# Opening of the kernel: order of filter and modulation work, and the loading of the filter bias and frequency columns

A Trainium2 kernel in raw Bass, reviewed for correctness before it was run.

## The reference

~~~python
import math
import jax, jax.numpy as jnp
from jax import lax
import numpy as np
D_MODEL = 1024
BATCH = 1
SEQ = 256
DEPTH = 2
GRID_W = 64
CTX_LEN = 256
EPS = 1e-6
N_MOD = 6
HEAD_DIM = 64
N_Q_HEADS = 8
N_KV_HEADS = 2
Q_PER_KV = N_Q_HEADS // N_KV_HEADS
WINDOW = 128
ATTN_BLOCK = 128
BAND = 3 * ATTN_BLOCK
ROPE_BASE = 10000.0
FNET_GROUPS = 4
FNET_GROUP_DIM = 128
FNET_WIDTH = FNET_GROUPS * FNET_GROUP_DIM
HYENA_WIDTH = 512
HYENA_ORDER = 2
SHORT_CONV = 3
FILTER_EMB = 33
FILTER_BANDS = (FILTER_EMB - 1) // 2
FILTER_HIDDEN = 64
DECAY_TARGET = 1e-2
FAST_DECAY_PCT = 0.3
SLOW_DECAY_PCT = 1.5
ATTN_WIDTH = N_Q_HEADS * HEAD_DIM
KV_WIDTH = N_KV_HEADS * HEAD_DIM
N_BRANCHES = 3
Q_OFF = 0
K_OFF = Q_OFF + ATTN_WIDTH
V_OFF = K_OFF + KV_WIDTH
F_OFF = V_OFF + KV_WIDTH
H_OFF = F_OFF + FNET_WIDTH
G_OFF = H_OFF + (HYENA_ORDER + 1) * HYENA_WIDTH
IN_WIDTH = G_OFF + N_BRANCHES * D_MODEL
N_EXPERTS = 16
N_GROUPS = 4
EXPERTS_PER_GROUP = N_EXPERTS // N_GROUPS
TOP_K = 2
EXPERT_FF = 1024
EXPERT_BLOCK = 128
kernel_name = 'hybrid_gated_attn_fnet_hyena_moe_dit'
def rms_norm(x, g):
    xf = x.astype(jnp.float32)
    y = xf * lax.rsqrt(jnp.mean(xf * xf, axis=-1, keepdims=True) + EPS)
    return (y * g.astype(jnp.float32)).astype(x.dtype)
def modulate(h, shift, scale):
    return h * (1 + scale) + shift
def axial_rope(x, rows, cols):
    n_freq = HEAD_DIM // 4
    freqs = ROPE_BASE ** (-jnp.arange(n_freq, dtype=jnp.float32) / n_freq)
    def rotate(xa, pos):
        ang = pos.astype(jnp.float32)[:, None] * freqs
        cos = jnp.cos(ang)[None, :, None, :]
        sin = jnp.sin(ang)[None, :, None, :]
        x1, x2 = xa[..., :n_freq], xa[..., n_freq:]
        return jnp.concatenate([x1 * cos - x2 * sin, x1 * sin + x2 * cos], axis=-1)
    half = HEAD_DIM // 2
    out = jnp.concatenate([rotate(x[..., :half], rows), rotate(x[..., half:], cols)], axis=-1)
    return out.astype(x.dtype)
def banded_attention(q, k, v, kc, vc, sink):
    bsz, n = q.shape[:2]
    nb = n // ATTN_BLOCK
    scale = HEAD_DIM ** -0.5
    qb = q.reshape(bsz, nb, ATTN_BLOCK, N_KV_HEADS, Q_PER_KV, HEAD_DIM)
    pad = ((0, 0), (ATTN_BLOCK, ATTN_BLOCK), (0, 0), (0, 0))
    def band(t):
        tb = jnp.pad(t, pad).reshape(bsz, nb + 2, ATTN_BLOCK, N_KV_HEADS, HEAD_DIM)
        return jnp.concatenate([tb[:, :-2], tb[:, 1:-1], tb[:, 2:]], axis=2)
    kb, vb = band(k), band(v)
    s_band = jnp.einsum('bnqhgd,bnkhd->bnhgqk', qb, kb).astype(jnp.float32) * scale
    qpos = jnp.arange(n, dtype=jnp.int32).reshape(nb, ATTN_BLOCK)
    kpos = (jnp.arange(nb, dtype=jnp.int32)[:, None] - 1) * ATTN_BLOCK + jnp.arange(BAND, dtype=jnp.int32)[None, :]
    kp = kpos[:, None, :]
    valid = (kp >= 0) & (kp < n) & (jnp.abs(kp - qpos[:, :, None]) <= WINDOW)
    s_band = jnp.where(valid[None, :, None, None], s_band, jnp.finfo(jnp.float32).min)
    s_ctx = jnp.einsum('bnqhgd,bchd->bnhgqc', qb, kc).astype(jnp.float32) * scale
    s_sink = jnp.broadcast_to(sink.astype(jnp.float32).reshape(1, 1, N_KV_HEADS, Q_PER_KV, 1, 1),
                              s_band.shape[:-1] + (1,))
    p = jax.nn.softmax(jnp.concatenate([s_band, s_ctx, s_sink], axis=-1), axis=-1)
    n_ctx = kc.shape[1]
    p_band = p[..., :BAND].astype(v.dtype)
    p_ctx = p[..., BAND:BAND + n_ctx].astype(v.dtype)
    o = jnp.einsum('bnhgqk,bnkhd->bnqhgd', p_band, vb) + jnp.einsum('bnhgqc,bchd->bnqhgd', p_ctx, vc)
    return o.reshape(bsz, n, ATTN_WIDTH)
def context_attention(q, kc, vc, sink):
    bsz, n = q.shape[:2]
    scale = HEAD_DIM ** -0.5
    qg = q.reshape(bsz, n, N_KV_HEADS, Q_PER_KV, HEAD_DIM)
    s = jnp.einsum('bqhgd,bkhd->bhgqk', qg, kc).astype(jnp.float32) * scale
    s_sink = jnp.broadcast_to(sink.astype(jnp.float32).reshape(1, N_KV_HEADS, Q_PER_KV, 1, 1), s.shape[:-1] + (1,))
    p = jax.nn.softmax(jnp.concatenate([s, s_sink], axis=-1), axis=-1)[..., :-1]
    o = jnp.einsum('bhgqk,bkhd->bqhgd', p.astype(vc.dtype), vc)
    return o.reshape(bsz, n, ATTN_WIDTH)
def fourier_mix(u):
    bsz, n, _ = u.shape
    ug = u.astype(jnp.float32).reshape(bsz, n, FNET_GROUPS, FNET_GROUP_DIM)
    y = jnp.fft.fft2(ug, axes=(1, 3), norm='ortho').real
    return y.reshape(bsz, n, FNET_WIDTH).astype(u.dtype)
def short_conv(u, w, b):
    up = jnp.pad(u, ((0, 0), (1, 1), (0, 0)))
    return up[:, :-2] * w[0] + up[:, 1:-1] * w[1] + up[:, 2:] * w[2] + b
def hyena_filters(n, w1, b1, freq, w2, b2, w3):
    pos = jnp.arange(n, dtype=jnp.float32)
    t = pos / max(n - 1, 1)
    omega = 2.0 * math.pi * pos / n
    bands = jnp.linspace(1e-4, FILTER_BANDS - 1, FILTER_BANDS, dtype=jnp.float32)
    feats = jnp.concatenate([t[:, None], jnp.cos(omega[:, None] * bands), -jnp.sin(omega[:, None] * bands)], axis=-1)
    h = jnp.sin(freq * (feats @ w1 + b1))
    h = jnp.sin(freq * (h @ w2 + b2))
    h = (h @ w3).reshape(n, HYENA_ORDER, 2, HYENA_WIDTH)
    deltas = jnp.abs(jnp.linspace(math.log(DECAY_TARGET) / SLOW_DECAY_PCT, math.log(DECAY_TARGET) / FAST_DECAY_PCT,
                                  HYENA_WIDTH, dtype=jnp.float32))
    h = h * jnp.exp(-t[:, None] * deltas)[:, None, None, :]
    fwd, bwd = h[:, :, 0], h[:, :, 1]
    k = jnp.concatenate([fwd, jnp.zeros_like(fwd[:1]), bwd[:0:-1]], axis=0)
    return k / jnp.sum(jnp.abs(k), axis=0, keepdims=True)
def fft_long_conv(u, k):
    n = u.shape[1]
    uf = jnp.fft.rfft(u, n=2 * n, axis=1)
    kf = jnp.fft.rfft(k, n=2 * n, axis=0)
    return jnp.fft.irfft(uf * kf[None], n=2 * n, axis=1)[:, :n]
def hyena_mix(u, conv_w, conv_b, filt, hyena_bias):
    n = u.shape[1]
    z = short_conv(u, conv_w, conv_b).astype(jnp.float32)
    v, x1, x2 = jnp.split(z, HYENA_ORDER + 1, axis=-1)
    k = hyena_filters(n, *filt)
    bias = hyena_bias.astype(jnp.float32)
    y = v
    for o, gate in enumerate((x1, x2)):
        y = gate * (fft_long_conv(y, k[:, o]) + y * bias[o])
    return y.astype(u.dtype)
def mix_tokens(p, kc, vc, pos, sink, conv_w, conv_b, filt, hyena_bias, w_ba, w_bf, w_bh, w_out):
    bsz, n, _ = p.shape
    q = p[..., Q_OFF:K_OFF].reshape(bsz, n, N_Q_HEADS, HEAD_DIM)
    if pos is None:
        ya = context_attention(q, kc, vc, sink)
    else:
        rows, cols = pos
        k = p[..., K_OFF:V_OFF].reshape(bsz, n, N_KV_HEADS, HEAD_DIM)
        v = p[..., V_OFF:F_OFF].reshape(bsz, n, N_KV_HEADS, HEAD_DIM)
        ya = banded_attention(axial_rope(q, rows, cols), axial_rope(k, rows, cols), v, kc, vc, sink)
    yf = fourier_mix(p[..., F_OFF:H_OFF])
    yh = hyena_mix(p[..., H_OFF:G_OFF], conv_w, conv_b, filt, hyena_bias)
    ga, gf, gh = jnp.split(jax.nn.sigmoid(p[..., G_OFF:]), N_BRANCHES, axis=-1)
    merged = ga * (ya @ w_ba) + gf * (yf @ w_bf) + gh * (yh @ w_bh)
    return merged @ w_out
def moe_ffn(h, w_router, b_router, w_gate, w_up, w_down):
    shape = h.shape
    tok = h.reshape(-1, D_MODEL)
    n_tok = tok.shape[0]
    aff = jax.nn.sigmoid((tok @ w_router).astype(jnp.float32))
    biased = (aff + b_router.astype(jnp.float32)).reshape(n_tok, N_GROUPS, EXPERTS_PER_GROUP)
    group_score = lax.top_k(biased, TOP_K)[0].sum(axis=-1)
    g_sel = jnp.argmax(group_score, axis=-1).astype(jnp.int32)
    in_group = jnp.take_along_axis(biased, g_sel[:, None, None], axis=1)[:, 0]
    e_idx = g_sel[:, None] * EXPERTS_PER_GROUP + lax.top_k(in_group, TOP_K)[1]
    w_sel = jnp.take_along_axis(aff, e_idx, axis=1)
    w_sel = w_sel / jnp.sum(w_sel, axis=-1, keepdims=True)
    n_asg = n_tok * TOP_K
    flat_e = e_idx.reshape(-1)
    flat_tok = jnp.repeat(jnp.arange(n_tok, dtype=jnp.int32), TOP_K)
    order = jnp.argsort(flat_e)
    se = flat_e[order]
    counts = jnp.bincount(flat_e, length=N_EXPERTS)
    padded = (counts + EXPERT_BLOCK - 1) // EXPERT_BLOCK * EXPERT_BLOCK
    pad_end = jnp.cumsum(padded)
    pad_start = pad_end - padded
    start = jnp.cumsum(counts) - counts
    dest = pad_start[se] + jnp.arange(n_asg, dtype=jnp.int32) - start[se]
    n_rows = -(-n_asg // EXPERT_BLOCK) * EXPERT_BLOCK + N_EXPERTS * EXPERT_BLOCK
    n_blk = n_rows // EXPERT_BLOCK
    row_tok = jnp.full((n_rows,), n_tok, jnp.int32).at[dest].set(flat_tok[order])
    row_w = jnp.zeros((n_rows,), jnp.float32).at[dest].set(w_sel.reshape(-1)[order])
    blk_expert = jnp.minimum(
        jnp.searchsorted(pad_end, jnp.arange(n_blk, dtype=pad_end.dtype) * EXPERT_BLOCK, side='right'),
        N_EXPERTS - 1)
    tok_pad = jnp.concatenate([tok, jnp.zeros((1, D_MODEL), tok.dtype)], axis=0)
    xs = tok_pad[row_tok].reshape(n_blk, EXPERT_BLOCK, D_MODEL)
    def expert_block(args):
        xb, e = args
        hb = jax.nn.silu(xb @ w_gate[e]) * (xb @ w_up[e])
        return hb @ w_down[e]
    ys = lax.map(expert_block, (xs, blk_expert)).reshape(n_rows, D_MODEL)
    out = jnp.zeros((n_tok + 1, D_MODEL), ys.dtype).at[row_tok].add(ys * row_w[:, None].astype(ys.dtype))
    return out[:n_tok].reshape(shape)
def setup_inputs(seed: int = 0) -> dict:
    key = jax.random.key(seed)
    ks = jax.random.split(key, 32)
    D = D_MODEL
    L = DEPTH
    def nrm(k, shape, scale):
        return scale * jax.random.normal(k, shape, jnp.float32)
    return {
        'x': nrm(ks[0], (BATCH, SEQ, D), 1.0),
        'c': nrm(ks[1], (BATCH, D), 1.0),
        'ctx': nrm(ks[2], (BATCH, CTX_LEN, D), 1.0),
        'c_ctx': nrm(ks[3], (D,), 1.0),
        'w_mod': nrm(ks[4], (L, D, N_MOD * D), 0.5 * D ** -0.5),
        'b_mod': nrm(ks[5], (L, N_MOD * D), 0.02),
        'norm_mix': 1.0 + nrm(ks[6], (L, D), 0.02),
        'norm_ffn': 1.0 + nrm(ks[7], (L, D), 0.02),
        'w_in': nrm(ks[8], (L, D, IN_WIDTH), D ** -0.5),
        'attn_sink': nrm(ks[9], (L, N_Q_HEADS), 0.5),
        'conv_w': nrm(ks[10], (L, SHORT_CONV, (HYENA_ORDER + 1) * HYENA_WIDTH), SHORT_CONV ** -0.5),
        'conv_b': nrm(ks[11], (L, (HYENA_ORDER + 1) * HYENA_WIDTH), 0.02),
        'filt_w1': nrm(ks[12], (L, FILTER_EMB, FILTER_HIDDEN), FILTER_EMB ** -0.5),
        'filt_b1': nrm(ks[13], (L, FILTER_HIDDEN), 0.02),
        'filt_freq': 1.0 + nrm(ks[14], (L, FILTER_HIDDEN), 0.02),
        'filt_w2': nrm(ks[15], (L, FILTER_HIDDEN, FILTER_HIDDEN), FILTER_HIDDEN ** -0.5),
        'filt_b2': nrm(ks[16], (L, FILTER_HIDDEN), 0.02),
        'filt_w3': nrm(ks[17], (L, FILTER_HIDDEN, HYENA_ORDER * 2 * HYENA_WIDTH), FILTER_HIDDEN ** -0.5),
        'hyena_bias': nrm(ks[18], (L, HYENA_ORDER, HYENA_WIDTH), 0.5),
        'w_branch_attn': nrm(ks[19], (L, ATTN_WIDTH, D), ATTN_WIDTH ** -0.5),
        'w_branch_fnet': nrm(ks[20], (L, FNET_WIDTH, D), FNET_WIDTH ** -0.5),
        'w_branch_hyena': nrm(ks[21], (L, HYENA_WIDTH, D), HYENA_WIDTH ** -0.5),
        'w_out': nrm(ks[22], (L, D, D), D ** -0.5),
        'w_router': nrm(ks[23], (D, N_EXPERTS), D ** -0.5),
        'b_router': nrm(ks[24], (N_EXPERTS,), 0.01),
        'w_exp_gate': nrm(ks[25], (L, N_EXPERTS, D, EXPERT_FF), D ** -0.5),
        'w_exp_up': nrm(ks[26], (L, N_EXPERTS, D, EXPERT_FF), D ** -0.5),
        'w_exp_down': nrm(ks[27], (L, N_EXPERTS, EXPERT_FF, D), EXPERT_FF ** -0.5),
        'norm_final': 1.0 + nrm(ks[28], (D,), 0.02),
    }
def reference(x, c, ctx, c_ctx, w_mod, b_mod, norm_mix, norm_ffn, w_in, attn_sink, conv_w, conv_b,
              filt_w1, filt_b1, filt_freq, filt_w2, filt_b2, filt_w3, hyena_bias,
              w_branch_attn, w_branch_fnet, w_branch_hyena, w_out,
              w_router, b_router, w_exp_gate, w_exp_up, w_exp_down, norm_final):
    bsz, n_lat, _ = x.shape
    n_ctx = ctx.shape[1]
    ROWS = n_lat // GRID_W
    rows = jnp.repeat(jnp.arange(ROWS, dtype=jnp.int32), GRID_W)
    cols = jnp.tile(jnp.arange(GRID_W, dtype=jnp.int32), ROWS)
    xl, xc = x, ctx
    silu_c = jax.nn.silu(c)
    silu_cc = jax.nn.silu(c_ctx)
    for l in range(DEPTH):
        last = l == DEPTH - 1
        mod_l = jnp.split(silu_c @ w_mod[l] + b_mod[l], N_MOD, axis=-1)
        mod_c = jnp.split(silu_cc @ w_mod[l] + b_mod[l], N_MOD, axis=-1)
        sh1, sc1, g1, sh2, sc2, g2 = [m[:, None, :] for m in mod_l]
        csh1, csc1, cg1, csh2, csc2, cg2 = mod_c
        filt = (filt_w1[l], filt_b1[l], filt_freq[l], filt_w2[l], filt_b2[l], filt_w3[l])
        mixer_weights = (attn_sink[l], conv_w[l], conv_b[l], filt, hyena_bias[l],
                         w_branch_attn[l], w_branch_fnet[l], w_branch_hyena[l], w_out[l])
        hl = modulate(rms_norm(xl, norm_mix[l]), sh1, sc1)
        hc = modulate(rms_norm(xc, norm_mix[l]), csh1, csc1)
        if last:
            kv_c = hc @ w_in[l][:, K_OFF:F_OFF]
        else:
            pc = hc @ w_in[l]
            kv_c = pc[..., K_OFF:F_OFF]
        kc = kv_c[..., :KV_WIDTH].reshape(bsz, n_ctx, N_KV_HEADS, HEAD_DIM)
        vc = kv_c[..., KV_WIDTH:].reshape(bsz, n_ctx, N_KV_HEADS, HEAD_DIM)
        pl = hl @ w_in[l]
        xl = xl + g1 * mix_tokens(pl, kc, vc, (rows, cols), *mixer_weights)
        if not last:
            xc = xc + cg1 * mix_tokens(pc, kc, vc, None, *mixer_weights)
        experts = (w_exp_gate[l], w_exp_up[l], w_exp_down[l])
        h2l = modulate(rms_norm(xl, norm_ffn[l]), sh2, sc2)
        xl = xl + g2 * moe_ffn(h2l, w_router, b_router, *experts)
        if not last:
            h2c = modulate(rms_norm(xc, norm_ffn[l]), csh2, csc2)
            xc = xc + cg2 * moe_ffn(h2c, w_router, b_router, *experts)
    return rms_norm(xl, norm_final)
_drawn_inputs = setup_inputs
def setup_inputs(seed=0):
    import zlib
    import numpy as np
    out = dict(_drawn_inputs(seed))
    spreads = {}
    factors = {'norm_mix': 2.902,
     'attn_sink': 64.0,
     'conv_b': 8.0,
     'filt_b1': 8.0,
     'filt_freq': 8.0,
     'filt_b2': 5.009,
     'norm_final': 7.356}
    for name, (base, spread) in spreads.items():
        noise = np.random.default_rng([zlib.crc32(name.encode()), seed]).standard_normal(out[name].shape)
        drawn = base * np.exp(spread * noise) if base else spread * noise
        out[name] = __import__('jax').numpy.asarray(drawn.astype(out[name].dtype))
    for name, factor in factors.items():
        out[name] = (out[name] * factor).astype(out[name].dtype)
    return out
~~~

## The kernel before

This version passed the check below.

Parts that the change does not touch are left out, as marked.

~~~python
from contextlib import ExitStack
import concourse.bass as bass
from concourse import mybir
F32 = mybir.dt.float32
F32R = mybir.dt.float32r
I32 = mybir.dt.int32
ALU = mybir.AluOpType
ACT = mybir.ActivationFunctionType
AX = mybir.AxisListType
P = 128
D = 1024
KB = D // P
SEQ = 256
DEPTH = 2
HD = 64
NH = 8
NKV = 2
NE = 16
EPS = 1e-6
HY = 512
CH = 512
SLOT = KB * CH
HALF = SLOT // 2
N_RAW, N_SPLIT = 6, 3
N_BANK = 7
MOD_BANK = 7
UNIT = 4 * CH
PER_EXPERT = 12
PER_LAYER = PER_EXPERT * NE
W_OFF = {"q": 0, "kv": 512, "f": 768, "v": 1280, "x1": 1792, "x2": 2304, "ga": 2816, "gf": 3840, "gh": 4864}
ROWS_PER_PART = 64
OVER_BLOCKS = [3, 1]
MAGIC = 12582912.0
TWO_PI = (6.28125, 0.0019350051879882812, 3.019915981956753e-07)
INV_2PI = 0.15915494309189535
PI = 3.1415925
C_ID, C_TRI, C_ONE = 0, 128, 256
C_DFT = 384
C_INV = C_DFT + 2 * 6 * P
C_ROPE = C_INV + 4 * SEQ
C_MASK = C_ROPE + 2 * 4 * HD
C_EXP = C_MASK + 2 * 512
C_END = C_EXP + 64
# ... lines 44 to 46 left out
def plan_jobs(l):
    T = tokens_of(l)
    S = list(range(len(T) // 2))
# ... lines 50 to 102 left out
        for half in range(2):
            job("dve", "mT", l, tb, half)
    for k in range(len(T) + 2):
        if k < len(T):
            for n in range(2):
                job("dve", "o", l, n, T[k])
        if 1 <= k <= len(T):
            for half in range(2):
                job("act", "hT", l, 1, T[k - 1], half)
        if k >= 2:
            job("act", "r", l, T[k - 2])
    job("dve", "cnt", l)
    job("dve", "tot", l)
    return out
def filter_jobs(l, g):
    taps = [[("f3", l, o, sign, tt) for sign in (1, 0) for tt in range(2)] for o in range(2)]
    spec = [[("fk", l, o, b) for b in range(5)] for o in range(2)]
    return [[("fl", l, 1)], [("fl", l, 2)], taps[0], [("fn", l, 0)], spec[0] + taps[1], [("fn", l, 1)], spec[1]][g]
GROUPS = [(l, part) for l in range(DEPTH) for part in range(3)]
SCALE_ROWS = [(2, 3), (), (0, 1)]
BIAS_LOADS = [4 + len(SCALE_ROWS[part]) for _, part in GROUPS]
UNITS_BEFORE = [0, KB, 5 * KB, 6 * KB]
RIDES = [{(br, "g", k): 1 for br in range(3) for k in range(8)}
         | {(br, "b", k): 1 for br in range(3) for k in (1, 3, 5)[:3 if br < 2 else 2]},
         {(k // 8, "g", k % 8): 1 for k in range(2, 24, 3)}]
OPENING = [("filter", 0, 0), ("unit", 0), ("unit", 1), ("filter", 0, 1), ("unit", 2), ("unit", 3), ("filter", 0, 2),
           ("filter", 0, 3), ("unit", 4), ("unit", 5), ("filter", 0, 4), ("unit", 6), ("unit", 7), ("group", 0),
           ("filter", 0, 5), ("filter", 0, 6)]
def hybrid_kernel(nc, A, out):
    jobs = []
    for kind, *what in OPENING:
        if kind == "filter":
            jobs += [(n, "dve") for n in filter_jobs(*what)]
    for l in range(DEPTH):
        for g in range(7 if l else 0):
            jobs += [(n, "dve") for n in filter_jobs(l, g)]
        jobs += plan_jobs(l)
    order = [n for n, _ in jobs]
    taker = dict(jobs)
    DONE = {n: i + 1 for i, n in enumerate(order)}
    TAKEN, seen = {}, {"act": 0, "dve": 0}
    for n in order:
        seen[taker[n]] += 1
        TAKEN[n] = seen[taker[n]]
    def w_in(l, name, n, cols):
        o = W_OFF[name] + n * CH
        return A["w_in"][l, :, o:o + cols].rearrange("(k p) n -> p k n", p=P)
    mix = []
    layer_start = []
    for l in range(DEPTH):
        layer_start.append(len(mix))
        last = tokens_of(l)[-1]
        for c in ("v", "x1", "x2", "q", "kv", "f"):
            mix.append((("in", l, c), w_in(l, c, 0, 256 if c == "kv" else CH), ("in", l, c, 3 if c == "kv" else last)))
        for br, (g, wb) in enumerate((("ga", "w_branch_attn"), ("gf", "w_branch_fnet"), ("gh", "w_branch_hyena"))):
            mix.append((("g", l, br, 0), w_in(l, g, 0, CH), ("g", l, br, 0, last)))
            mix.append((("g", l, br, 1), w_in(l, g, 1, CH), ("g", l, br, 1, last)))
# ... lines 160 to 174 left out
    SPLIT = [(key, last) for key, _, last in mix if key[0] in ("in", "g", "b", "o")]
    SPLIT_NO = {key: i for i, (key, _) in enumerate(SPLIT)}
    ctx = ExitStack()
    with ctx:
        def sb(name, shape, dt=F32):
            return ctx.enter_context(nc.sbuf_tensor(name, shape, dt))
        def sem(name):
            return ctx.enter_context(nc.semaphore(name))
        bank = [ctx.enter_context(nc.psum_tensor(f"bank{i}", [P, 512], F32)) for i in range(8)]
# ... lines 184 to 202 left out
        M = 3 * SLOT
# ... lines 204 to 234 left out
        PT = work[:, 2048:3072].rearrange("p (i k n) -> p i k n", i=2, k=4)
# ... lines 236 to 278 left out
        branch_hi = parts("branch_hi", [P, 4, 512], ring_at + 4 * (M + 4096))
        branch_lo = [parts(f"branch_lo{br}", [P, 4, 512], mixed_at + 4 * at) for br, at in enumerate((3072, 5120, 0))]
        mT_lo = parts("mT_lo", [P, 4, KB, P], ring_at + 4 * M)
        o_hi = parts("o_hi", [P, 4, 2 * CH], ring_at + 4 * (M + 8192))
# ... lines 283 to 287 left out
        fcols = sb("fcols", [P, 3 * DEPTH + 1])
        fcol = fcols[:, 0:3 * DEPTH].rearrange("p (l i) -> p l i", l=DEPTH)
        side = fcols[:, 3 * DEPTH:]
        stat = sb("stat", [P, 5, 4])
# ... lines 292 to 300 left out
        most = sb("most", [P, 1], I32)
        pace = fcol[:, 0, 0:2]
        idx_beyond = c_raw[:, 0, :].rearrange("p (i t) -> p i t", i=2).bitcast(I32)
        spec_dram = nc.dram_tensor("spec_dram", (DEPTH, P, 2 * 5 * HY), F32, kind="Internal").ap()
        x_dram = nc.dram_tensor("x_dram", (P * 2, D), F32, kind="Internal").ap()
        mod_dram = nc.dram_tensor("mod_dram", (DEPTH, 2, 6, D), F32, kind="Internal").ap()
        hp_dram = nc.dram_tensor("hp_dram", (DEPTH * 2, SEQ + 2, 3 * HY), F32, kind="Internal").ap()
        ys_dram = nc.dram_tensor("ys_dram", (P * NE, D), F32, kind="Internal").ap()
        ys_over = [nc.dram_tensor(f"ys_over{l}", (P * NE * OVER_BLOCKS[l], D), F32, kind="Internal").ap()
                   for l in range(DEPTH)]
        h2_of = [nc.dram_tensor(f"h2_dram{l}", (P * len(tokens_of(l)), D), F32, kind="Internal").ap() for l in range(DEPTH)]
        row_tok_of = [nc.dram_tensor(f"row_tok{l}", (P * ROWS_PER_PART, 1), I32, kind="Internal").ap()
# ... lines 313 to 331 left out
        ab_loaded = sem("ab_loaded")
        g_loaded = sem("g_loaded")
        squared = sem("squared")
        scaled = sem("scaled")
        var_ready = sem("var_ready")
        root_ready = sem("root_ready")
        rows_ready = sem("rows_ready")
        filt_loaded = [sem(f"filt_loaded{i}") for i in range(DEPTH)]
        taps_loaded = [sem(f"taps_loaded{i}") for i in range(DEPTH)]
        four_loaded = sem("four_loaded")
        bias_loaded = sem("bias_loaded")
        sin_in = sem("sin_in")
        spec_stored = [sem(f"spec_stored{i}") for i in range(2)]
        spec_loaded = sem("spec_loaded")
        x_loaded = sem("x_loaded")
        x_stored = sem("x_stored")
        split_hi = sem("split_hi")
        split_lo = sem("split_lo")
        split_used = sem("split_used")
        hT_high = sem("hT_high")
        mT_high = sem("mT_high")
        branch_high = sem("branch_high")
        branch_low = sem("branch_low")
        sin_out = sem("sin_out")
        abs_ready = sem("abs_ready")
        hid_ready = sem("hid_ready")
        diff_abs = sem("diff_abs")
        hp_stored = [sem(f"hp_stored{i}") for i in range(2)]
        max_ready = sem("max_ready")
        exp_done = sem("exp_done")
        sink_in = sem("sink_in")
        sink_exp = sem("sink_exp")
        ya_ready = sem("ya_ready")
        convw_loaded = [sem(f"convw_loaded{i}") for i in range(2)]
        stage_loaded = [sem(f"stage_loaded{i}") for i in range(2)]
        conv_done = sem("conv_done")
        spec_ready = sem("spec_ready")
        y_ready = sem("y_ready")
        merged_ready = sem("merged_ready")
        h2_stored = [sem(f"h2_stored{i}") for i in range(2)]
        aff_ready = sem("aff_ready")
        sel_ready = sem("sel_ready")
        idx_ready = sem("idx_ready")
        scattered = sem("scattered")
        idx_loaded = sem("idx_loaded")
        xs_loaded = [sem(f"xs_loaded{i}") for i in range(2)]
        xt_mm = sem("xt_mm")
        xt_hi = sem("xt_hi")
        xt_lo = sem("xt_lo")
        hi_done = sem("hi_done")
        lo_done = sem("lo_done")
        w_used = sem("w_used")
        silu_done = sem("silu_done")
# ... lines 385 to 400 left out
        T_BEFORE = [0, 4]
        SQUARES = [0, 4, 8, 12, 14]
        ROOTS = [0, 1, 5, 6, 8]
        ROWS_AT = {(0, 0): 0, (0, 1): 4, (1, 0): 8, (1, 1): 12}
        N_SMALL = 16 * 4
# ... lines 406 to 425 left out
        def quarter_w(l, name, e, q):
            rows = slice(2 * P * q, 2 * P * (q + 1))
            if isinstance(e, int):
                return A[name][l, e, rows, :].rearrange("(p k) n -> p (k n)", k=2)
            return A[name][l, bass.ds(e, 1), rows, :].rearrange("o (p k) n -> p (o k n)", k=2)
        def quarter(key, q):
            cols = 256 if key[0] == "in" and key[2] == "kv" else CH
            at = slot_at[key][0] * SLOT + q * 2 * cols
            return slice(at, at + 2 * cols), 2 * cols
        def high_of(key, q):
            return (o_hi if key[0] == "o" and key[2] == 1 else m_hi)[:, q, :]
        def raw(i):
            return ring[:, i * HALF:(i + 1) * HALF]
        EXPERT_CHUNKS = (("w_exp_gate", 0), ("w_exp_up", 0), ("w_exp_gate", 1), ("w_exp_up", 1),
                         ("w_exp_down", 0), ("w_exp_down", 1))
        EXPERT_W = ("w_exp_gate", "w_exp_up", "w_exp_down")
# ... lines 442 to 457 left out
            return ((w3[l][0:64, :, :], w[0]), (w3[l][64:128, :, :], w[1]),
                    (decay[l], A["k_decay"].rearrange("p (i n) -> p i n", i=3)[:, 0:2, :]))
        @block.sync
        def _(sp):
            owner = [None] * N_RAW
            def wait_place(i):
                if owner[i] is not None:
                    sp.wait_ge(owner[i][0], owner[i][1])
            def conv_weights(l, c):
                if c == 2:
                    sp.wait_ge(conv_done, 3 * T_BEFORE[l] + len(tokens_of(l)))
                w, loaded = conv_w[c % 2], convw_loaded[c % 2]
                sp.dma_start(w[:, 0:3, :], A["conv_w"][l, :, c * HY:(c + 1) * HY].partition_broadcast(P)).then_inc(loaded, 16)
                sp.dma_start(w[:, 3, :], A["conv_b"][l, c * HY:(c + 1) * HY].partition_broadcast(P)).then_inc(loaded, 16)
            def conv_rows(l, c, s):
                i = 3 * T_BEFORE[l] + c * len(tokens_of(l)) + 2 * s
                for b in range(2):
                    sp.wait_ge(hp_stored[b], 16 * (i // 2 + 1))
                for tt in range(2):
                    if i >= 2:
                        sp.wait_ge(conv_done, i - 1)
                    for j in range(3):
                        r = tt * P + j
                        sp.dma_start(stage[:, i % 2, j, :], hp_dram[2 * l + s, r:r + P, c * HY:(c + 1) * HY])\
                            .then_inc(stage_loaded[i % 2], 16)
                    i += 1
            for i, name in enumerate(("filt_b1", "filt_freq", "filt_b2")):
                for rows in (slice(0, 64), slice(64, P)):
                    sp.dma_start(fcol[rows, :, i], A[name].rearrange("l h -> h l")).then_inc(filt_loaded[0], 16)
            for dst, src in filter_weights(0):
                sp.dma_start(dst, src).then_inc(filt_loaded[0], 16)
            for u in range(KB):
                dst, loaded, _ = unit_at(u)
                sp.dma_start(dst, unit_src(u)).then_inc(loaded, 16)
                if u == 1:
                    for to, w in tap_weights(0):
                        sp.dma_start(to, w).then_inc(taps_loaded[0], 16)
                if u == 3:
                    sp.dma_start(const[:, :], A["k_const"]).then_inc(const_loaded, 16)
            owner[3] = (unit_used, 1)
            n = 0
            for l in range(DEPTH):
                until = layer_start[l + 1] if l + 1 < DEPTH else len(mix)
                while n < until:
                    key, src, last = mix[n]
                    s = slot_at[key][0]
                    if key[0] == "b":
                        dst = ring[:, s * SLOT:(s + 1) * SLOT].rearrange("p (k n) -> p k n", k=4)
                    else:
                        dst = slot(s, src.shape[-1])
                    k2 = src.shape[1] // 2
                    for half in range(2):
                        wait_place(2 * s + half)
                        part = slice(half * k2, (half + 1) * k2)
                        sp.dma_start(dst[:, part, :], src[:, part, :]).then_inc(slot_loaded[2 * s + half], 16)
                        owner[2 * s + half] = (mm_done, DONE[last])
# ... lines 514 to 559 left out
                with sp.If(busiest > P):
                    sp.wait_ge(w_used, (l + 1) * PER_LAYER)
                    def load_all(e, done):
                        if done is not None:
                            sp.wait_ge(o["d"], done)
                        for c, (name, half) in enumerate(EXPERT_CHUNKS):
                            sp.dma_start(slot(c), expert_w(l, name, e, half)).then_inc(o["w"], 16)
                    load_all(0, None)
# ... lines 568 to 580 left out
        def _(pool):
# ... lines 582 to 635 left out
            for l in range(DEPTH):
                T = tokens_of(l)
# ... lines 638 to 675 left out
                pool.dma_start(A_bc, rows_of(l, 4)).then_inc(ab_loaded, 16)
                for k, tb in enumerate(T):
                    if k == len(T) - 1:
                        pool.wait_ge(dve_took, TAKEN[("o", l, 1, T[-1])])
# ... lines 680 to 695 left out
                if l + 1 < DEPTH:
                    pool.wait_ge(dve_took, TAKEN[("tot", l)])
                    for dst, src in filter_weights(l + 1):
                        pool.dma_start(dst, src).then_inc(filt_loaded[l + 1], 16)
                    for dst, src in tap_weights(l + 1):
                        pool.dma_start(dst, src).then_inc(taps_loaded[l + 1], 16)
# ... lines 702 to 718 left out
                with pool.If(busiest > P):
# ... lines 720 to 736 left out
                    pool.wait_ge(o["pace"], 2 * m_over + 1)
                for k, tb in enumerate(T):
                    for i2, got in ((0, got_a), (1, got_b)):
                        pool.indirect_dma_start(got[:, k, :], None, ys_dram[:, :],
                                                bass.IndirectOffsetOnAxis(ap=idx_tok[:, i2, tb:tb + 1], axis=0),
                                                bounds_check=P * NE - 1, oob_is_err=False).then_inc(got_loaded[k], 16)
                with pool.If(busiest > P):
                    for k, tb in enumerate(T):
                        pool.wait_ge(got_loaded[k], 32 * (l + 1))
                        for i2, got in ((0, got_a), (1, got_b)):
                            pool.indirect_dma_start(got[:, k, :], None, ys_over[l][:, :],
                                                    bass.IndirectOffsetOnAxis(ap=idx_beyond[:, i2, tb:tb + 1], axis=0),
                                                    bounds_check=P * m_over - 1, oob_is_err=False).then_inc(o["got"], 16)
                    pool.wait_ge(o["got"], 32 * len(T))
                nc.gpsimd.tensor_tensor(pace, pace, pace, ALU.subtract).then_inc(got_ready, 1)
                pool.wait_ge(got_ready, l + 1)
                if l + 1 < DEPTH:
                    for tb in range(2):
                        pool.wait_ge(combined, tb + 1)
                        pool.dma_start(x_dram[tb * P:(tb + 1) * P, :], x[:, tb, :]).then_inc(x_stored, 16)
                    store_spectra(l + 1)
                    pool.wait_ge(x_stored, 32)
            pool.dma_start(final_w, A["norm_final"].partition_broadcast(P)).then_inc(final_loaded, 16)
            pool.wait_ge(final_loaded, 16)
        @block.scalar
        def _(act):
            took = [0]
            def take(name):
                assert taker[name] == "act" and TAKEN[name] == took[0] + 1, name
                took[0] += 1
                act.wait_ge(mm_done, DONE[name])
                return bank[(DONE[name] - 1) % N_BANK]
            act.dma_start(c_raw[:, 0, :], A["c"].rearrange("o (p k) -> p (o k)", p=P)).then_inc(c_loaded, 16)
            act.dma_start(c_raw[:, 1, :], A["c_ctx"].rearrange("(p k) -> p k", p=P)).then_inc(c_loaded, 16)
            act.wait_ge(c_loaded, 32)
            nc.scalar.activation(c_act[:, :, :], c_raw[:, :, :].rearrange("p s k -> p k s"), ACT.Silu).then_inc(c_ready, 1)
            def squares(ph, tbs, ready):
                for k, tb in enumerate(tbs):
                    ready(k)
                    dump = [hexp.rearrange("p i n -> p (i n)")] if ph == 2 else [hrow[:, i, :] for i in range(2)]
                    if k >= len(dump):
                        act.wait_ge(squared, SQUARES[ph] + k + 1 - len(dump))
                    nc.scalar.activation(dump[k % len(dump)], x[:, tb, :], ACT.Square,
                                         accum_out=stat[:, 0, k:k + 1]).then_inc(squared, 1)
            def square_of(ph, k, tb):
                out = h2row[k]
                nc.scalar.activation(out, x[:, tb, :], ACT.Square, accum_out=stat[:, 0, k:k + 1]).then_inc(squared, 1)
            def root(ph, at, nt, n=0):
                act.wait_ge(var_ready, ROOTS[ph] + n + 1)
                nc.scalar.activation(stat[:, 2, at:at + nt], stat[:, 1, at:at + nt], ACT.Sqrt).then_inc(root_ready, 1)
            def split_high(key):
                c = SPLIT_NO[key]
                s, v = slot_at[key]
                for q in range(4):
                    act.wait_ge(slot_loaded[2 * s + q // 2], v)
                    if c == 0:
                        act.wait_ge(unit_used, KB)
                    elif key[0] == "o" and key[2] == 1:
                        T = tokens_of(key[1])
                        act.wait_ge(dve_took, TAKEN[("b", key[1], 2, 1, T[min(q, len(T) - 1)])])
                    else:
# ... lines 798 to 818 left out
            def filter_step(l, g):
                if g < 2:
                    rows = slice(0, 64 if g == 0 else P)
                    act.wait_ge(sin_in, 2 * l + g + 1)
                    nc.scalar.activation(hid[rows, 2 + g, :], hid[rows, 0, :], ACT.Sin).then_inc(sin_out, 1)
                if g in (2, 4):
                    o = g // 4
# ... lines 826 to 830 left out
            for kind, *what in OPENING:
                if kind == "filter":
                    filter_step(*what)
                    if what == [0, 4]:
# ... lines 835 to 839 left out
            for l in range(DEPTH):
                T = tokens_of(l)
# ... lines 842 to 849 left out
                if l == 0:
                    act.wait_ge(spec_stored[0], 16)
                for c, name in enumerate(("v", "x1", "x2")):
                    ahead = split_high(("in", l, ("x1", "x2", "q")[c]))
                    for _ in range(3):
                        next(ahead)
                    for k, tb in enumerate(T):
                        if k == len(T) // 2:
                            next(ahead)
# ... lines 859 to 873 left out
                act.wait_ge(conv_done, 3 * T_BEFORE[l] + 2 * len(T))
                for k, tb in enumerate(T):
                    if k == len(T) // 2:
                        next(ahead)
# ... lines 878 to 954 left out
                for tb in T:
                    for half in range(2):
                        high_parts(l, tb, half, ("mT", l, tb, half), mT_high)
                    for _ in range(4 // len(T)):
                        next(ahead)
                for k, tb in enumerate(T):
                    act.wait_ge(dve_took, TAKEN[("o", l, 1, tb)])
                    square_of(2 * l + 1, k, tb)
# ... lines 963 to 1059 left out
                act.wait_ge(got_ready, l + 1)
                for k, tb in enumerate(T):
                    act.wait_ge(got_loaded[k], 32 * (l + 1))
                    nc.scalar.activation(got_a[:, k, :], got_a[:, k, :], ACT.Copy, scale=w_tok[:, 0, k:k + 1])\
# ... lines 1064 to 1067 left out
        def _(dve):
# ... lines 1069 to 1073 left out
                dve.wait_ge(dve_step, steps[0])
            def take(name):
                assert taker[name] == "dve" and TAKEN[name] == took[0] + 1, name
                took[0] += 1
                dve.wait_ge(mm_done, DONE[name])
                return bank[(DONE[name] - 1) % N_BANK]
            def TT(o, a, b, op):
                return nc.vector.tensor_tensor(o, a, b, op)
            def modulation(g):
                part = GROUPS[g][1]
                rows, scale = group_stage(g)
                dve.wait_ge(unit_used, KB * (g + 1))
                dve.wait_ge(mod_bias_loaded, 16 * sum(BIAS_LOADS[:g + 1]))
                for j in range(4):
                    at = slice(32 * j, 32 * j + 2)
                    ins = TT(rows[at, :], bank[MOD_BANK][at, :], rows[at, :], ALU.add)
                    if j in SCALE_ROWS[part]:
                        link(ins)
                        ins = nc.vector.scalar_tensor_tensor(out=rows[at, :], in0=rows[at, :], scalar=1.0,
                                                             in1=scale[at, :], op0=ALU.add, op1=ALU.mult)
                    ins.then_inc(mod_made, 1)
            def hidden_layer(l, n):
                rows = slice(0, 64 if n == 0 else P)
                b = take(("fl", l, n + 1))
                h0, h1 = hid[rows, 0, :], hid[rows, 1, :]
                if n == 0:
                    dve.wait_ge(filt_loaded[0], 160)
                    if l:
                        dve.wait_ge(filt_loaded[l], 64)
                nc.vector.tensor_scalar(h0, b[rows, 0:SEQ], fcol[rows, l, 2 * n:2 * n + 1], fcol[rows, l, 1:2],
                                        ALU.add, ALU.mult).then_inc(dve_took, 1)
                dve.wait_ge(dve_took, took[0])
                link(nc.vector.tensor_scalar(h1, h0, INV_2PI, MAGIC, ALU.mult, ALU.add))
                link(nc.vector.tensor_scalar(h1, h1, -MAGIC, None, ALU.add))
                for part in TWO_PI:
                    link(nc.vector.scalar_tensor_tensor(out=h0, in0=h1, scalar=-part, in1=h0, op0=ALU.mult,
                                                        op1=ALU.add))
                nc.vector.tensor_scalar(h0, h0, PI, -PI, ALU.min, ALU.max).then_inc(sin_in, 1)
                dve.wait_ge(sin_out, 2 * l + n + 1)
                if n:
                    link(nc.vector.memset(hid[64:P, 3, 0:1], 0.0))
                    nc.vector.tensor_scalar(hid[:, 2, :], hid[:, 3, :], side, None, ALU.mult).then_inc(hid_ready, 1)
            def taps(l, o):
                if o:
                    dve.wait_ge(mm_done, DONE[("fk", l, 0, 4)])
                else:
                    dve.wait_ge(taps_loaded[l], 48)
                for sign in (1, 0):
                    for tt in range(2):
                        b = take(("f3", l, o, sign, tt))
                        TT(filt_pm[l][:, sign, tt, :], b[:, :], decay[l][:, tt, :], ALU.mult).then_inc(dve_took, 1)
                        dve.wait_ge(dve_took, took[0])
                for tt in range(2):
                    dve.wait_ge(diff_abs, 4 * l + 2 * o + tt + 1)
                    most_of = filt_abs[l][:, tt, :]
# ... lines 1129 to 1152 left out
            def inverse_rms(ph, at, nt, n=0):
                cols = slice(at, at + nt)
                s0, s1, s2, s3, s4 = (stat[:, i, cols] for i in range(5))
                dve.wait_ge(squared, SQUARES[ph] + at + nt)
# ... lines 1157 to 1171 left out
            for kind, *what in OPENING:
                if kind == "filter":
                    filter_step(*what)
                elif kind == "group":
                    modulation(*what)
            dve.wait_ge(small_loaded, N_SMALL)
# ... lines 1178 to 1225 left out
            for l in range(DEPTH):
                T = tokens_of(l)
# ... lines 1228 to 1262 left out
                low = split_low(("in", l, "f"))
                for k, tb in enumerate(T):
                    b = take(("in", l, "q", tb))
                    if k == 0:
# ... lines 1267 to 1359 left out
                for br in range(3):
                    for q, _ in enumerate(split_low(("g", l, br, 1))):
                        if (l, br, q) == (0, 2, 1):
                            modulation(3)
                    w = nt * P
                    dve.wait_ge(branch_high, 3 * l + br + 1)
                    TT(branch_lo[br][:, :, 0:w], branch_T[br][:, :, 0:w], branch_hi[:, :, 0:w].bitcast(F32),
                       ALU.subtract).then_inc(branch_low, 1)
                    for q, _ in enumerate(split_low(("b", l, br))):
                        if (l, br, q) == (0, 1, 0):
                            modulation(2)
# ... lines 1371 to 1408 left out
                dve.wait_ge(x_loaded, (64, 80)[l])
                for k, tb in enumerate(T):
                    for n in range(2):
                        b = take(("o", l, n, tb))
# ... lines 1413 to 1522 left out
                def low_of(bk, hi, lo, half, par, made, out_sem, v):
                    dve.wait_ge(made, v)
                    part = slice(4 * half, 4 * half + 4)
                    TT(lo[:, par, part, :], bk[:, :].rearrange("p (k n) -> p k n", k=4),
                       hi[:, par, part, :].bitcast(F32), ALU.subtract).then_inc(out_sem, 1)
# ... lines 1528 to 1581 left out
                dve.wait_ge(got_ready, l + 1)
                for k, tb in enumerate(T):
                    dve.wait_ge(got_loaded[k], 32 * (l + 1))
                    dve.wait_ge(scaled, T_BEFORE[l] + k + 1)
# ... lines 1586 to 1599 left out
        def _(pe):
# ... lines 1601 to 1611 left out
            def turn(dst, src, n):
                for j in range(n):
                    ins = nc.tensor.transpose(dst[:, j * P:(j + 1) * P], src[:, j * P:(j + 1) * P], ident)
                return ins
            unit = [0]
            def modulation():
                u = unit[0]
                unit[0] += 1
                g, k = u // KB, u % KB
                src, loaded, v = unit_at(u)
# ... lines 1622 to 1629 left out
                                           tile_position=(0, 32 * j))
                ins.then_inc(unit_used, 1)
            def ride(l, br, kind, at):
                if (br, kind, at) in RIDES[l]:
                    modulation()
            def taps(l, o):
                pe.wait_ge(hid_ready, l + 1)
                pe.wait_ge(taps_loaded[l], 48)
                for sign in (1, 0):
                    for tt in range(2):
                        b = begin("f3", l, o, sign, tt)
                        mm(b[:, :], hid[:, 3 - sign, tt * P:(tt + 1) * P], w3[l][:, o, :], True, True).then_inc(mm_done, 1)
            def tap_norm(l, o):
                pe.wait_ge(abs_ready, 4 * l + 2 * o + 2)
                b = begin("fn", l, o)
                for tt in range(2):
                    ins = mm(b[:, :], ones, filt_abs[l][:, tt, :], tt == 0, tt == 1)
                ins.then_inc(mm_done, 1)
            def tap_spectra(l, o):
                for k, (blk, sign) in enumerate(((FR0, 0), (FR1, 0), (FIZ, 1), (FI1, 1), (FRN, 0))):
                    b = begin("fk", l, o, k)
                    for tt in range(2):
                        ins = mm(b[:, :], dft[:, tt, blk, :], filt_pm[l][:, sign, tt, :], tt == 0, tt == 1)
                    ins.then_inc(mm_done, 1)
            def filter_step(l, g):
                if g == 0:
                    pe.wait_ge(filt_loaded[l], 64 if l else 160)
                    b = begin("fl", l, 1)
                    mm(b[0:64, 0:SEQ], w1[l], feats[l], True, True).then_inc(mm_done, 1)
                elif g == 1:
                    pe.wait_ge(sin_out, 2 * l + 1)
                    b = begin("fl", l, 2)
                    mm(b[:, 0:SEQ], w2[l], hid[0:64, 2, :], True, True).then_inc(mm_done, 1)
                elif g == 2:
                    taps(l, 0)
                elif g in (3, 5):
                    if l == 0 and g == 3:
                        pe.wait_ge(const_loaded, 16)
                    tap_norm(l, g // 4)
                elif g == 4:
                    tap_spectra(l, 0)
                    taps(l, 1)
                else:
                    tap_spectra(l, 1)
            for kind, *what in OPENING:
                if kind == "unit":
                    modulation()
                elif kind == "filter":
                    filter_step(*what)
            pe.wait_ge(small_loaded, N_SMALL)
            for l in range(DEPTH):
                T = tokens_of(l)
                nt = len(T)
# ... lines 1683 to 1761 left out
                for i in range(len(heads) + 3):
                    if i < len(heads):
                        tb, h = heads[i]
                        g, j = h // 4, h % 4
                        keys = slice(0, 512) if tb < 2 else slice(256, 512)
                        b = begin("sc", l, tb, h)
                        mm(b[:, 0:keys.stop - keys.start], qT[g * HD:(g + 1) * HD, j, tb * P:(tb + 1) * P],
# ... lines 1769 to 1774 left out
                    if i >= 3:
# ... lines 1776 to 1779 left out
                        b = begin("pv", l, tb, h)
                        for n, k in enumerate(kb):
                            ins = mm(b[:, 0:HD], PT[:, (i - 3) % 2, n, :], vrow[:, k, g * HD:(g + 1) * HD], n == 0,
                                     n == len(kb) - 1)
# ... lines 1784 to 1788 left out
                for o in range(2):
# ... lines 1790 to 1797 left out
                    for s in range(nt // 2):
                        pe.wait_ge(spec_ready, 2 * T_BEFORE[l] + 2 * (o * (nt // 2) + s + 1))
                        for tt in range(2):
# ... lines 1801 to 1803 left out
                            ins.then_inc(mm_done, 1)
                for k, tb in enumerate(T):
                    pe.wait_ge(y_ready, 2 * T_BEFORE[l] + nt + k + 1)
                    b = begin("yhT", l, tb)
                    turn(b, z[:, tb, 0, :], 4).then_inc(mm_done, 1)
                pe.wait_ge(act_took, TAKEN[("yhT", l, T[-1])])
                for br in range(3):
# ... lines 1811 to 1813 left out
                    for n in range(2):
                        banks = [begin("b", l, br, n, tb) for tb in T]
                        for q in range(4):
# ... lines 1817 to 1829 left out
                            ride(l, br, "b", 4 * n + q)
                for k, tb in enumerate(T):
                    pe.wait_ge(merged_ready, 2 * T_BEFORE[l] + nt + k + 1)
                    for half in range(2):
# ... lines 1834 to 1883 left out
                def product(bk, hi, lo, e, p, par):
                    pe.wait_ge(lo_done, ready_at(e, p) + Wb)
                    i = position(e, p) % N_SPLIT
                    for k in range(2):
                        kk = 2 * (p % 4) + k
                        first = p % 4 == 0 and k == 0
                        for n in range(2):
                            cols = slice(k * D + n * CH, k * D + (n + 1) * CH)
                            mm(bk[n][:, :], hi[:, par, kk, :], w_hi[:, i, cols], first, False)
                            mm(bk[n][:, :], hi[:, par, kk, :], w_lo[:, i, cols], False, False)
                        for n in range(2):
                            cols = slice(k * D + n * CH, k * D + (n + 1) * CH)
                            ins = mm(bk[n][:, :], lo[:, par, kk, :], w_hi[:, i, cols], False, p % 4 == 3 and k == 1)
                    ins.then_inc(w_used, 1)
# ... lines 1898 to 1962 left out
_INS = ['x', 'c', 'ctx', 'c_ctx', 'w_mod', 'b_mod', 'norm_mix', 'norm_ffn', 'w_in', 'attn_sink', 'conv_w', 'conv_b',
        'filt_w1', 'filt_b1', 'filt_freq', 'filt_w2', 'filt_b2', 'filt_w3', 'hyena_bias', 'w_branch_attn',
        'w_branch_fnet', 'w_branch_hyena', 'w_out', 'w_router', 'b_router', 'w_exp_gate', 'w_exp_up', 'w_exp_down',
        'norm_final']
def _constants():
# ... lines 1968 to 1996 left out
    for half, pos in ((0, t // 64), (1, t % 64)):
        a = (pos.astype(f32)[:, None] * freqs).astype(f32).astype(np.float64)
        c = slice(32 * half, 32 * half + 32)
        rope[:, 2, c] = np.concatenate([np.cos(a), np.cos(a)], 1)
        rope[:, 3, c] = np.concatenate([-np.sin(a), np.sin(a)], 1)
# ... lines 2002 to 2006 left out
    const[:, C_EXP:C_END] = np.tile(np.arange(16), 4)[None]
# ... lines 2008 to 2028 left out
def kernel(**inputs):
# ... lines 2030 to 2035 left out
    for name in _INS:
        a = _np.ascontiguousarray(inputs[name])
        arrays[f"in_{name}_dram"] = a
        aps[name] = nc.dram_tensor(f"in_{name}_dram", a.shape, _mybir.dt.from_np(a.dtype), kind="ExternalInput").ap()
    for name, a in _constants().items():
        arrays[f"in_{name}_dram"] = a
        aps[name] = nc.dram_tensor(f"in_{name}_dram", a.shape, _mybir.dt.from_np(a.dtype), kind="ExternalInput").ap()
    out = nc.dram_tensor("out_0_dram", (1, SEQ, D), _mybir.dt.float32, kind="ExternalOutput").ap()
# ... lines 2044 to 2047 left out
~~~

## The change

The change shortens the start of the kernel. The small filter columns (`filt_b1`, `filt_freq`, `filt_b2`) move from the sync queue to the scalar queue under their own semaphore `fcol_loaded`, so the first filter matmul waits only for the four weight DMAs. The second copy of `filt_b1` is dropped, because the first hidden layer works on 64 partitions. Modulation units 6 and 7 and group 0 now come before filter step 4, so the first modulation rows are ready sooner.

~~~diff
--- before.py
+++ after.py
@@ -125,9 +125,9 @@
 RIDES = [{(br, "g", k): 1 for br in range(3) for k in range(8)}
          | {(br, "b", k): 1 for br in range(3) for k in (1, 3, 5)[:3 if br < 2 else 2]},
          {(k // 8, "g", k % 8): 1 for k in range(2, 24, 3)}]
 OPENING = [("filter", 0, 0), ("unit", 0), ("unit", 1), ("filter", 0, 1), ("unit", 2), ("unit", 3), ("filter", 0, 2),
-           ("filter", 0, 3), ("unit", 4), ("unit", 5), ("filter", 0, 4), ("unit", 6), ("unit", 7), ("group", 0),
+           ("filter", 0, 3), ("unit", 4), ("unit", 5), ("unit", 6), ("unit", 7), ("group", 0), ("filter", 0, 4),
            ("filter", 0, 5), ("filter", 0, 6)]
 def hybrid_kernel(nc, A, out):
     jobs = []
     for kind, *what in OPENING:
@@ -354,8 +354,9 @@
         branch_low = sem("branch_low")
         sin_out = sem("sin_out")
         abs_ready = sem("abs_ready")
         hid_ready = sem("hid_ready")
+        fcol_loaded = sem("fcol_loaded")
         diff_abs = sem("diff_abs")
         hp_stored = [sem(f"hp_stored{i}") for i in range(2)]
         max_ready = sem("max_ready")
         exp_done = sem("exp_done")
@@ -480,11 +481,8 @@
                         r = tt * P + j
                         sp.dma_start(stage[:, i % 2, j, :], hp_dram[2 * l + s, r:r + P, c * HY:(c + 1) * HY])\
                             .then_inc(stage_loaded[i % 2], 16)
                     i += 1
-            for i, name in enumerate(("filt_b1", "filt_freq", "filt_b2")):
-                for rows in (slice(0, 64), slice(64, P)):
-                    sp.dma_start(fcol[rows, :, i], A[name].rearrange("l h -> h l")).then_inc(filt_loaded[0], 16)
             for dst, src in filter_weights(0):
                 sp.dma_start(dst, src).then_inc(filt_loaded[0], 16)
             for u in range(KB):
                 dst, loaded, _ = unit_at(u)
@@ -767,8 +765,11 @@
                 act.wait_ge(mm_done, DONE[name])
                 return bank[(DONE[name] - 1) % N_BANK]
             act.dma_start(c_raw[:, 0, :], A["c"].rearrange("o (p k) -> p (o k)", p=P)).then_inc(c_loaded, 16)
             act.dma_start(c_raw[:, 1, :], A["c_ctx"].rearrange("(p k) -> p k", p=P)).then_inc(c_loaded, 16)
+            for i, name in enumerate(("filt_b1", "filt_freq", "filt_b2")):
+                for rows in (slice(0, 64), slice(64, P))[:2 if i else 1]:
+                    act.dma_start(fcol[rows, :, i], A[name].rearrange("l h -> h l")).then_inc(fcol_loaded, 16)
             act.wait_ge(c_loaded, 32)
             nc.scalar.activation(c_act[:, :, :], c_raw[:, :, :].rearrange("p s k -> p k s"), ACT.Silu).then_inc(c_ready, 1)
             def squares(ph, tbs, ready):
                 for k, tb in enumerate(tbs):
@@ -1096,11 +1097,9 @@
                 rows = slice(0, 64 if n == 0 else P)
                 b = take(("fl", l, n + 1))
                 h0, h1 = hid[rows, 0, :], hid[rows, 1, :]
                 if n == 0:
-                    dve.wait_ge(filt_loaded[0], 160)
-                    if l:
-                        dve.wait_ge(filt_loaded[l], 64)
+                    dve.wait_ge(fcol_loaded, 80)
                 nc.vector.tensor_scalar(h0, b[rows, 0:SEQ], fcol[rows, l, 2 * n:2 * n + 1], fcol[rows, l, 1:2],
                                         ALU.add, ALU.mult).then_inc(dve_took, 1)
                 dve.wait_ge(dve_took, took[0])
                 link(nc.vector.tensor_scalar(h1, h0, INV_2PI, MAGIC, ALU.mult, ALU.add))
@@ -1652,9 +1651,9 @@
                         ins = mm(b[:, :], dft[:, tt, blk, :], filt_pm[l][:, sign, tt, :], tt == 0, tt == 1)
                     ins.then_inc(mm_done, 1)
             def filter_step(l, g):
                 if g == 0:
-                    pe.wait_ge(filt_loaded[l], 64 if l else 160)
+                    pe.wait_ge(filt_loaded[l], 64)
                     b = begin("fl", l, 1)
                     mm(b[0:64, 0:SEQ], w1[l], feats[l], True, True).then_inc(mm_done, 1)
                 elif g == 1:
                     pe.wait_ge(sin_out, 2 * l + 1)
~~~

## The check

The check is the build for the chip, then a run in the instruction-level simulator with its race detector on. The run must end, and the outputs must be finite and agree with the reference within bounds. The ways it can end:

A. it passes
B. a data race: two accesses to the same memory (SBUF, PSUM or DRAM) that nothing orders, a PSUM bank conflict among them
C. a semaphore race: a wait that different increments can meet, or an increment or clear that is not ordered with a wait and can change what the wait sees
D. deadlock or hang: instructions wait on each other for ever, whether the build finds the cycle, the simulator stops, or the run times out
E. NaN or inf turns up in an output or on the way
F. wrong values: finite, but they differ from the reference by more than the check allows
G. a read of memory that was never written or still holds another tile's data, or an access out of bounds
H. the build refuses the kernel: no space, an operand or instruction that the hardware rules do not allow, or a check of the builder such as low-precision accumulation
I. the chip stops the program with an error

## The review, before the run

**Job order and banks.** `jobs` takes only the "filter" entries of `OPENING`, and these still run 0 to 6. `DONE`, `TAKEN` and the bank rotation are therefore unchanged. Units use `MOD_BANK`, which is outside the seven rotating banks.

**Deadlock from the new order.** PE now runs units 4 to 7 before filter 4. DVE runs `modulation(0)` before filter 4 and waits with `dve.wait_ge(unit_used, KB * (g + 1))`, which is 8. PE reaches 8 without needing DVE's filter 4. The sync loop issues all eight unit loads with no wait between them. ScalarE's first split waits for `unit_used` at `KB`, which now comes earlier. One link is not visible: the pool code that loads the group 0 biases. A wait there on a filter 4 result would close a cycle, but the old order gives no reason for one.

**`filt_loaded[0]`.** The old 160 was six column DMAs (96) plus four weight DMAs (64). Four remain, so `pe.wait_ge(filt_loaded[l], 64)` is the full count for both layers.

**`fcol_loaded`.** The slice `[:2 if i else 1]` gives 1 + 2 + 2 = 5 DMAs, or 80. The only visible wait is for 80, the full total. The Trainium skill's DMA page says that only the full count shows that all data has landed, and this wait meets that. The DMAs are plain copies, and the scalar queue already carries the `c` loads.

**DVE's dropped `filt_loaded` wait.** `take(("fl", l, 1))` waits for the PE matmul, which itself waited for the weights. The order is kept through `mm_done`. The column DMAs carry both layers (`"l h -> h l"`), so layer 1 needs no further load.

**Hidden layer reads of `fcol`.**
- With n = 0 the rows are 0:64, columns 0 and 1, all loaded.
- With n = 1 the rows are 0:128, columns 2 and 1, both loaded on both halves.
- This arithmetic never reads column 0 on partitions 64 to 127, so dropping that copy is right for the hidden layers.

**The other reader of `fcol`.** The storage has an alias: `pace = fcol[:, 0, 0:2]`. It covers all 128 partitions of layer 0, columns 0 and 1. The pool engine runs `nc.gpsimd.tensor_tensor(pace, pace, pace, ALU.subtract).then_inc(got_ready, 1)` outside both `If` blocks, once per layer.

Before the change, `filt_b1` was copied to `slice(0, 64)` and `slice(64, P)`, so every element of `pace` was finite and the difference was zero. Now `fcol[64:128, 0, 0]` has no visible writer. The `filt_freq` DMAs fill column 1 only, and `side` is the separate last column of `fcols`.

The subtraction therefore reads 64 never-written elements at the end of layer 0. The simulator holds NaN there, and NaN minus NaN is NaN, written back into `pace`. No visible code uses the values of `pace`; the instruction exists for its semaphore. The final output would stay finite, but an instruction on the way has NaN as input and result. Only a left-out write to those elements, such as a memset of all of `fcols`, would save it, and none is shown. The same event could be reported as a read of unwritten memory.

**Races.** Pool's access to `pace` comes long after DVE's layer 0 reads, through `dve_took` waits. Layer 1's columns are different bytes. The column DMAs are ordered before pool through DVE's wait on `fcol_loaded`.

**Numerics.** No arithmetic on the result path changes.

**Least trust:** the missing upper half of `filt_b1`, against the 128-partition `pace` alias.

A 0.12, B 0.03, C 0.01, D 0.04, E 0.48, F 0.01, G 0.29, H 0.01, I 0.01

Forecast: E

## The result

The version read memory that it had not written, or went out of bounds.

~~~text
RuntimeError: Attempt to read data for sbuf tensor fcols (id: 33) accessed memory that's partially uninitialized
~~~

## The repair

A later version passed the same check. Against the failing version:

~~~diff
--- before.py
+++ after.py
@@ -761,19 +761,19 @@
             took = [0]
             def take(name):
                 assert taker[name] == "act" and TAKEN[name] == took[0] + 1, name
                 took[0] += 1
                 act.wait_ge(mm_done, DONE[name])
                 return bank[(DONE[name] - 1) % N_BANK]
             act.dma_start(c_raw[:, 0, :], A["c"].rearrange("o (p k) -> p (o k)", p=P)).then_inc(c_loaded, 16)
             act.dma_start(c_raw[:, 1, :], A["c_ctx"].rearrange("(p k) -> p k", p=P)).then_inc(c_loaded, 16)
             for i, name in enumerate(("filt_b1", "filt_freq", "filt_b2")):
-                for rows in (slice(0, 64), slice(64, P))[:2 if i else 1]:
+                for rows in (slice(0, 64), slice(64, P)):
                     act.dma_start(fcol[rows, :, i], A[name].rearrange("l h -> h l")).then_inc(fcol_loaded, 16)
             act.wait_ge(c_loaded, 32)
             nc.scalar.activation(c_act[:, :, :], c_raw[:, :, :].rearrange("p s k -> p k s"), ACT.Silu).then_inc(c_ready, 1)
             def squares(ph, tbs, ready):
                 for k, tb in enumerate(tbs):
                     ready(k)
                     dump = [hexp.rearrange("p i n -> p (i n)")] if ph == 2 else [hrow[:, i, :] for i in range(2)]
                     if k >= len(dump):
                         act.wait_ge(squared, SQUARES[ph] + k + 1 - len(dump))
@@ -1092,19 +1092,19 @@
                         link(ins)
                         ins = nc.vector.scalar_tensor_tensor(out=rows[at, :], in0=rows[at, :], scalar=1.0,
                                                              in1=scale[at, :], op0=ALU.add, op1=ALU.mult)
                     ins.then_inc(mod_made, 1)
             def hidden_layer(l, n):
                 rows = slice(0, 64 if n == 0 else P)
                 b = take(("fl", l, n + 1))
                 h0, h1 = hid[rows, 0, :], hid[rows, 1, :]
                 if n == 0:
-                    dve.wait_ge(fcol_loaded, 80)
+                    dve.wait_ge(fcol_loaded, 96)
                 nc.vector.tensor_scalar(h0, b[rows, 0:SEQ], fcol[rows, l, 2 * n:2 * n + 1], fcol[rows, l, 1:2],
                                         ALU.add, ALU.mult).then_inc(dve_took, 1)
                 dve.wait_ge(dve_took, took[0])
                 link(nc.vector.tensor_scalar(h1, h0, INV_2PI, MAGIC, ALU.mult, ALU.add))
                 link(nc.vector.tensor_scalar(h1, h1, -MAGIC, None, ALU.add))
                 for part in TWO_PI:
                     link(nc.vector.scalar_tensor_tensor(out=h0, in0=h1, scalar=-part, in1=h0, op0=ALU.mult,
                                                         op1=ALU.add))
                 nc.vector.tensor_scalar(h0, h0, PI, -PI, ALU.min, ALU.max).then_inc(sin_in, 1)
~~~

## Which parts matter

Each of these was run through the same check:

- only the part of the repair at lines 770 to 770 (from `for rows in (slice(0, 64), slice(64, P))[:2 if i else 1]:`) of the failing version: failed with a semaphore race ("SemaphoreRace: DVE (I-3463) waits for semaphore $161 fcol_loaded >= 80, which can be met by Activation (I-1437) (incremented it to 16), Activation (I-1438) (incremented it to 32), Activation (I-1439) (incremented it to 48), Activation (I-1440) (incremented it to 64), Activation (I-1441) (incremented it to 80) and also by Activation (I-1438) (incremented it to 32), Activation (I-1439) (incremented it to 48), Activation (I-1440) (incremented it to 64), Activation (I-1441) (incremented it to 80), Activation (I-1442) (incremented it to 96): on hardware the w")
- only the part of the repair at lines 1101 to 1101 (from `dve.wait_ge(fcol_loaded, 80)`) of the failing version: deadlocked ("DeadlockException: Deadlock detected! / simulate(): machine quiescent with 51 timeline(s) still parked — deadlock: /   core 0 I-1445: parked on SemWait { wait: SyncWait { sync_type: semaphore, id: 145, ant_name: Some("sin_in"), wait_mode: sem_ge_imm, wait_value: Some(1), wait_reg: None }, receive_overhead_ns: 8 }")

## Why

The change moved the small filter columns to the scalar queue and loaded `filt_b1` on one half of the partitions only. In `for rows in (slice(0, 64), slice(64, P))[:2 if i else 1]:` the value i = 0 gives a tuple of one, `slice(0, 64)`. `fcol[64:128, :, 0]` is then written by no load shown. The old loop wrote both halves.

For the filter arithmetic that is enough. `hidden_layer` reads column 0 only when n = 0, and then on 64 partitions. With n = 1 it reads columns 2 and 1 on 128 partitions, and both are loaded in full.

The same bytes have a second name: `pace = fcol[:, 0, 0:2]`. It covers all 128 partitions of columns 0 and 1 of layer 0. After the gathers, outside both `If` blocks, the pool engine runs `nc.gpsimd.tensor_tensor(pace, pace, pace, ALU.subtract).then_inc(got_ready, 1)`. It is the only reader shown that touches column 0 above partition 63.

Of its 128 × 2 elements, 64 have no earlier writer in the code shown. This fits the message: a read of `fcols` that is "partially uninitialized". The simulator refused the read itself, so no NaN result came into question.

The cause of the repair's success is the first changed line, which restores six DMAs and so writes the missing half. This cures the fault, because the bytes then hold data before the subtraction reads them. The second line follows from the count: six DMAs add 96, so the wait becomes `dve.wait_ge(fcol_loaded, 96)`.

The runs of the parts show that the two must go together.
- With six DMAs and the wait left at 80, the check reports a semaphore race: increments 16 to 80 can meet the wait, and so can those of a set that omits one DMA and includes the sixth. The wait no longer names a fixed set of five.
- With five DMAs and a wait of 96, the run deadlocks. In code order, DVE waits for `fcol_loaded` in `hidden_layer` before the line that ends in `.then_inc(sin_in, 1)`. ScalarE has issued its five column DMAs earlier, then reaches `act.wait_ge(sin_in, 2 * l + g + 1)`, which is 1 for layer 0 and step 0. The count stops at 80, DVE never passes, and ScalarE stays parked on `sin_in`. The message names no engine, but its wait for `sin_in` at 1 matches this line. The printed text names only that one of 51 parked timelines.

The new order of `OPENING`, the move to the scalar queue and the PE wait on `filt_loaded[l]` at 64 all stay in the later version that passed. They have nothing to do with the fault.

The evidence does not settle which instruction made the refused read, since the message gives only the tensor. A reader in lines left out cannot be excluded. A different cure, if the subtraction is that reader, would be to point `pace` at `fcol[:, 0, 1:3]`, which the five DMAs write in full on all partitions. That is not run.

## On a chip

Nothing in the code shown suggests harm to the result: the subtraction would work on whatever bytes lie there, write back into `pace`, and still raise `got_ready`, and no other line shown uses its values. This rests on the code shown only, and no run on a chip is shown.

## The review in hindsight

The review found the cause: the missing upper half of `filt_b1` against the 128-partition `pace`, and it named that place as the one to trust least. It chose E at 0.48 over G at 0.29, and the result was G.

The step that went wrong is "The simulator holds NaN there, and NaN minus NaN is NaN, written back into `pace`." It took for granted that the read would be let through and that the fault would show in the value. The message settles this: the simulator checks whether the bytes read were written, and it refused the read of `fcols`. Operands are read before any result is made, so an operand with 64 of its 256 elements never written was stopped before a NaN result could arise. The review saw this possibility in "The same event could be reported as a read of unwritten memory" but ranked it second.

The decisive step was right. After proving that the hidden layers never need the dropped half, it looked for other names of the same storage. Its counts of 64 and 80 also hold: the repaired version keeps the 64, and no run shown objects to five DMAs with a wait of 80.

## What to carry to other kernels

When a load is trimmed because its main reader does not need all of it, search for every alias of the destination, including views used only as dummy operands. A `tensor_tensor` kept only for its semaphore still reads its operands, and each of those elements must have a writer that is ordered before the read. When the number of DMAs on a semaphore changes, recount every wait on it against the new full total in the same edit: here too low a wait gave a semaphore race, and too high a wait gave a deadlock.
